# A change to a kernel

A Trainium2 kernel in raw Bass. Each change is traced through the code before it is run; then its result is given, and at the end why.

## The inputs

From the reference program:

~~~python
D_MODEL = 1024
BATCH = 1
SEQ = 2048
DEPTH = 1
PL_DIM = 256
MIX_WIDTH = D_MODEL
DIFF_WIDTH = MIX_WIDTH // 2
RWKV_WIDTH = MIX_WIDTH - DIFF_WIDTH
DIFF_HEAD_DIM = 64
DIFF_HEADS = DIFF_WIDTH // (2 * DIFF_HEAD_DIM)
RWKV_HEAD = 64
RWKV_HEADS = RWKV_WIDTH // RWKV_HEAD
D_DECAY_LORA = 64
D_AAA_LORA = 64
D_GATE_LORA = 160
IN_COLS = 3 * DIFF_WIDTH + 3 * RWKV_WIDTH
ROPE_THETA = 10000.0
Q_BLOCK = 128
NORM_EPS = 1e-6
SUBLN_EPS = 1e-5
GN_EPS = 64e-5
N_GROUPS = 4
EXPERTS_PER_GROUP = 8
N_EXPERTS = N_GROUPS * EXPERTS_PER_GROUP
TOP_K = 2
D_EXPERT = 512
MOE_BLOCK = 128
MAX_POS_OFFSET = 1024
kernel_name = "hymba_diffattn_rwkv7_hmoe_block"
~~~

The reference program's inputs, by name, type and shape:

~~~text
x: float32 [1, 2048, 1024]
p: float32 [1, 1, 2048, 256]
positions: int32 [1, 2048]
attn_norm_g: float32 [1, 1024]
w_in: float32 [1, 1024, 3072]
q_norm_g: float32 [1, 64]
k_norm_g: float32 [1, 64]
lambda_q1: float32 [1, 64]
lambda_k1: float32 [1, 64]
lambda_q2: float32 [1, 64]
lambda_k2: float32 [1, 64]
diff_out_g: float32 [1, 128]
mu_rkv: float32 [1, 3, 512]
mu_wag: float32 [1, 3, 1024]
w0: float32 [1, 512]
w_lora_a: float32 [1, 1024, 64]
w_lora_b: float32 [1, 64, 512]
a0: float32 [1, 512]
a_lora_a: float32 [1, 1024, 64]
a_lora_b: float32 [1, 64, 512]
g_lora_a: float32 [1, 1024, 160]
g_lora_b: float32 [1, 160, 512]
k_k: float32 [1, 512]
k_a: float32 [1, 512]
r_k: float32 [1, 8, 64]
gn_w: float32 [1, 512]
gn_b: float32 [1, 512]
w_out: float32 [1, 1024, 1024]
moe_norm_g: float32 [1, 1024]
w_group: float32 [1, 1024, 4]
w_expert_router: float32 [1, 4, 1024, 8]
w_gate: float32 [1, 32, 1024, 512]
w_up: float32 [1, 32, 1024, 512]
w_down: float32 [1, 32, 512, 1024]
w_pl: float32 [1, 256, 1024]
pl_norm_g: float32 [1, 1024]
pl_gate_norm_g: float32 [1, 1024]
w_pl_gate: float32 [1, 1024, 1024]
~~~

## The kernel

This version passes the check below. Parts that the changes do not touch are left out, as marked.

~~~python
import math
from contextlib import ExitStack, nullcontext
import numpy as np
import concourse.bass as bass
from concourse import mybir
F32 = mybir.dt.float32
I32 = mybir.dt.int32
BF16 = mybir.dt.bfloat16
U32 = mybir.dt.uint32
ALU = mybir.AluOpType
ACT = mybir.ActivationFunctionType
AX = mybir.AxisListType
P = 128
SEQ, D = 2048, 1024
TILES = SEQ // P
KD = D // P
QKV = 1536
RW = 512
# ... lines 19 to 21 left out
DH = 64
# ... lines 23 to 25 left out
BANK = 512
# ... lines 27 to 33 left out
def phase_project(nc, t, ident):
# ... lines 35 to 47 left out
    Z = {key: n for n, key in enumerate(order)}
    NAMES = (("zr",), ("q", "k"), ("v",), ("zk", "zv"))
    BANKS = 4
    def by_scalar(key):
        return key[0] in ("g", "q") or (key[0] == "v" and key[1] % 2 == 0)
    ACT_EV = {key: n + 1 for n, key in enumerate(k for k in order if by_scalar(k))}
    DVE_EV = {key: n + 1 for n, key in enumerate(k for k in order if not by_scalar(k))}
# ... lines 55 to 59 left out
    with ExitStack() as ctx:
        sb = lambda n, s, d=F32: ctx.enter_context(nc.sbuf_tensor(n, s, d))
# ... lines 62 to 139 left out
        def _(sp):
# ... lines 141 to 221 left out
            sp.wait_ge(ev_dve, DVE_EV[("a", TILES - 1)])
# ... lines 223 to 271 left out
        def _(act):
# ... lines 273 to 301 left out
            def evac(key):
                act.wait_ge(z_done, Z[key] + 1)
                wait_free_stage(act, key)
                n = STAGED[key]
                nc.scalar.copy(stage[n % Z_STAGES][:], pZ[:, Z[key] % BANKS, :]).then_inc(ev_act, 1)
                act.wait_ge(ev_act, ACT_EV[key])
                act.sem_inc(staged[n % Z_STAGES], 1)
            def lora_out(i):
                for name in ("w", "a"):
                    n = STAGED[(name, i)]
                    act.wait_ge(ev_dve, DVE_EV[(name, i)])
# ... lines 313 to 363 left out
            for i in range(TILES):
# ... lines 365 to 370 left out
                act.wait_ge(ev_dve, DVE_EV[("k", i)])
# ... lines 372 to 385 left out
        def _(dve):
# ... lines 387 to 405 left out
            def evac(key):
                n = STAGED[key]
                dve.wait_ge(z_done, Z[key] + 1)
                wait_free_stage(dve, key)
                bank = pZ[:, Z[key] % BANKS, :]
                if key[0] in ("w", "a"):
                    nc.vector.tensor_tensor(stage[n % Z_STAGES][:], bank, bias[:, ("w", "a").index(key[0]), :], ALU.add).then_inc(ev_dve, 1)
                else:
                    nc.vector.tensor_copy(stage[n % Z_STAGES][:], bank).then_inc(ev_dve, 1)
                    dve.wait_ge(ev_dve, DVE_EV[key])
                    dve.sem_inc(staged[n % Z_STAGES], 1)
            def evac_mixed(name, i):
                now, past = STAGED[(name, i)], STAGED[(name + "_past", i)]
                bank = pZ[:, Z[(name, i)] % BANKS, :]
# ... lines 420 to 424 left out
                nc.vector.tensor_tensor(stage[now % Z_STAGES][:], bank, stage[past % Z_STAGES][:], ALU.subtract).then_inc(ev_dve, 1)
                dve.wait_ge(ev_dve, DVE_EV[(name, i)])
# ... lines 427 to 505 left out
            def rotate(i):
# ... lines 507 to 514 left out
                half = [P, 32, h]
# ... lines 516 to 519 left out
                nc.vector.tensor_reduce(qss[:], qsq[:], AX.X, ALU.add).then_inc(qss_done, 1)
# ... lines 521 to 527 left out
                nc.vector.tensor_tensor(q3, q3, qrs[:].unsqueeze(2).broadcast_to([P, 16, DH]), ALU.mult).then_inc(rot_done, 1)
            for i in range(TILES):
                dve.wait_ge(z_done, Z[("k", i)] + 1)
                nc.vector.tensor_copy(qk[i % 2][:, BANK:D], pZ[:, Z[("k", i)] % BANKS, :]).then_inc(ev_dve, 1)
                dve.wait_ge(ev_dve, DVE_EV[("k", i)])
# ... lines 533 to 547 left out
        def _(pe):
# ... lines 549 to 555 left out
            def free_bank(key):
                n = Z[key] - BANKS
                if n >= 0:
                    if by_scalar(order[n]):
                        pe.wait_ge(ev_act, ACT_EV[order[n]])
                    else:
                        pe.wait_ge(ev_dve, DVE_EV[order[n]])
                return pZ[:, Z[key] % BANKS, :]
            def chunk(p, i, name, c):
                m = p * TILES + i
                bank = free_bank((name, i))
                for k in range(KD):
                    if i == 0 and k % KP == 0:
                        pe.wait_ge(w_low, W_ORDER.index(c) * W_PIECES + k // KP + 1)
# ... lines 570 to 658 left out
def phase_attention(nc, t, ident, ahead, spent=()):
# ... lines 660 to 681 left out
    with ExitStack() as ctx:
        sb = lambda n, s, d=F32: ctx.enter_context(nc.sbuf_tensor(n, s, d))
        sem = lambda n: t["semctx"].enter_context(nc.semaphore(n))
# ... lines 685 to 693 left out
        sums = [sb(f"prob_sums{s}", [P, 3, 2]) for s in range(2)]
# ... lines 695 to 704 left out
        consts = sem("B_consts"); half = sem("B_half"); gained = sem("B_gain"); lam_s = sem("B_lam_sum"); lam_e = sem("B_lam_exp")
# ... lines 706 to 717 left out
        def _(sp):
# ... lines 719 to 733 left out
            def load_ahead(i, n):
                name, src = (("sig", t["lo"][0]), ("a", t["lo"][1]), ("z", t["zn"]), ("rkv", t["zr"]))[n]
                sp.dma_start(ahead[name][i][:], src[i * P:(i + 1) * P, :]).then_inc(ahead["z_in"][i], 16)
            def load_params():
                for name in ("k_k", "k_a", "r_k"):
                    src = t[name].rearrange("h n -> (h n)") if name == "r_k" else t[name]
                    sp.dma_start(ahead[name][:], src.partition_broadcast(P)).then_inc(par_in, 16)
# ... lines 741 to 754 left out
        def _(pool):
# ... lines 756 to 762 left out
            def first_sums():
                z, rkv = ahead["z"][0], ahead["rkv"][0]
                pool.wait_ge(ahead["z_in"][0], 512)
                for c in (1, 0, 2):
                    cols = slice(c * RW, (c + 1) * RW)
# ... lines 768 to 786 left out
        def _(act):
# ... lines 788 to 816 left out
            def turned(n):
                for h, u in combined_beside(n):
                    copy_aT(h, u)
                    if u == 0 and h >= 1:
                        take_o(h - 1)
# ... lines 822 to 833 left out
        def _(dve):
            dve.wait_ge(consts, 1)
            nc.vector.tensor_copy(mask_h[:], mask[:])
            nc.vector.tensor_copy(ident_h[:], ident[:]).then_inc(half, 1)
# ... lines 838 to 843 left out
            nc.vector.tensor_reduce(lsum[:], lprod[:], AX.X, ALU.add).then_inc(lam_s, 1)
# ... lines 845 to 849 left out
            def maxima(n):
# ... lines 851 to 853 left out
                if c == 0:
                    nc.vector.tensor_reduce(now, scores_of(n, W[g][c]), AX.X, ALU.max, negate=True).then_inc(max_done, 1)
# ... lines 856 to 906 left out
        def _(pe):
            pe.wait_ge(half, 1)
# ... lines 909 to 971 left out
HV = 8
CK = 64
# ... lines 974 to 976 left out
class Events:
    def __init__(self, sem, names):
        self.sem, self.at = sem, {n: k + 1 for k, n in enumerate(names)}
        assert len(self.at) == len(names)
        self.n, self.seen = len(names), 0
    def value(self, name, step):
        return self.nth(self.at[name], step)
    def nth(self, k, step):
        return step * self.n + (self.n + k)
    def in_order(self, name):
        assert self.at[name] == self.seen % self.n + 1, (name, self.seen % self.n)
        self.seen += 1
# ... lines 989 to 1005 stand in the diff
QUARTER = P // 4
CHUNKS = (slice(0, CK), slice(CK, 2 * CK))
def bank_of(name):
    return MAIN_JOBS.index(name) % BANKS if name in MAIN_JOBS else BANKS + PREP_JOBS.index(name) % 2
def before_in_bank(name):
    k = PE_JOBS.index(name)
    for back, names in ((0, PE_JOBS[:k]), (1, PE_JOBS[k:])):
        same = [other for other in names if bank_of(other) == bank_of(name)]
        if same:
            return same[-1], back
def ahead_inputs(nc, ctx, top):
    sem = lambda n: ctx.enter_context(nc.semaphore(n))
    at = [top + k * KD * BANK * 4 for k in range(2)]
# ... lines 1019 to 1023 left out
def ahead_masks(nc, mixes, masks, ahead):
    right = lambda n, shape, d=F32: masks.enter_context(nc.sbuf_tensor(n, shape, d, side="right"))
    ahead["mix"] = [mixes.enter_context(nc.sbuf_tensor(f"d_mix{s}", [P, D], F32, side="right")) for s in range(2)]
# ... lines 1027 to 1032 left out
def make_masks(pool, ahead, made):
    cst, maskG, maskC, i64, ind, bits = (ahead[n] for n in ("cst", "maskG", "maskC", "i64", "ind", "bits"))
    pool.iota(bits[:, 0, :], pattern=[[0, CK]], base=0, channel_multiplier=1)
    pool.iota(bits[:, 1, :], pattern=[[1, CK]], base=0, channel_multiplier=0).then_inc(made, 1)
# ... lines 1037 to 1056 left out
def make_levels(nc, dve, ahead, made):
    bits, lv = ahead["bits"], ahead["lv"]
# ... lines 1059 to 1063 left out
    for b in range(len(LEVELS)):
# ... lines 1065 to 1069 left out
        nc.vector.tensor_tensor(lv[:, b, :], lv[:, b, :], bits[:, 1, :], ALU.mult)
        dve.drain()
def phase_rwkv(nc, t, ident, ahead):
    with ExitStack() as ctx:
        sb = lambda n, s, d=F32: ctx.enter_context(nc.sbuf_tensor(n, s, d))
        sem = lambda n: t["semctx"].enter_context(nc.semaphore(n))
        two = lambda n, s, d=F32: [sb(f"{n}{k}", s, d) for k in range(2)]
        z, rkv, sig, a = (ahead[n] for n in ("z", "rkv", "sig", "a")); g = two("c_g", [P, RW])
        k_k, k_a, r_k, kk0, cst, maskG, maskC, i64, ind, lv = (ahead[n] for n in ("k_k", "k_a", "r_k", "kk0", "cst", "maskG", "maskC", "i64", "ind", "lv"))
        gn_w = sb("c_gnw", [P, RW]); gn_b = sb("c_gnb", [P, RW])
        Pt = sb("c_P", [P, RW]); iP = sb("c_invP", [P, RW]); cumsb = sb("c_cum", [P, RW]); Pex = sb("c_Pex", [P, RW])
# ... lines 1081 to 1092 stand in the diff
        y = sb("c_y", [P, RW]); s1 = sb("c_s1", [P, HV]); s2 = sb("c_s2", [P, HV]); rsy = sb("c_rsy", [P, HV]); yo = sb("c_yo", [P, RW])
        tiny = sb("c_tiny", [P, HV])
        ps = ctx.enter_context(nc.psum_tensor("p_ring", [P, 8, BANK], F32))
        z_in = ahead["z_in"]; g_in = [sem(f"C_g_in{k}") for k in range(2)]; par = sem("C_params"); o_out = sem("C_out")
        cs_p = sem("C_zero_state"); passed = t["passed"] = sem("passed")
        PE = Events(sem("C_pe"), PE_JOBS); AC = Events(sem("C_act"), ACT_EV)
        DV = Events(sem("C_dve"), DVE_EV); PO = Events(sem("C_pool"), POOL_EV)
        block = ctx.enter_context(nc.Block())
        def bank(name):
            return ps[:, bank_of(name), :]
# ... lines 1103 to 1120 left out
        def _(sp):
            for dst, name in ((gn_w, "gn_w"), (gn_b, "gn_b")):
                sp.dma_start(dst[:], t[name].partition_broadcast(P)).then_inc(par, 16)
            def after(e, name, i):
                sp.wait_ge(e.sem, e.value(name, i))
# ... lines 1126 to 1128 left out
            def load_third(i, k, c, dst, name):
                if i >= TILES:
                    return load_w_out(i - TILES, k, c + (0 if name == "zn" else 3))
                p, cols = slice(k * QUARTER, (k + 1) * QUARTER), slice(c * RW, (c + 1) * RW)
                sp.dma_start(dst[i % 2][p, cols], t[name][i * P + k * QUARTER:i * P + (k + 1) * QUARTER, cols]).then_inc(z_in[i % 2], 16)
# ... lines 1134 to 1141 left out
            def store(i, k):
                p = slice(k * P // 2, (k + 1) * P // 2)
                sp.dma_start(t["mix"][(i - 1) * P + k * P // 2:(i - 1) * P + (k + 1) * P // 2, RW:2 * RW], yo[p, :]).then_inc(o_out, 16)
# ... lines 1145 to 1148 left out
            for i in range(TILES):
                after(PE, "pc", i - 1)
                after(PO, "ex", i - 1)
                for k, job in enumerate(("G3b", "G1b", "G2b", "Tr0")):
                    after(PE, job, i)
                    load_lora(i + 2, k, 0, sig)
                after(DV, "kp", i - 1)
                for k, job in enumerate(("X1a", "X1b", "Wa", "TX1a")):
                    after(PE, job, i)
                    load_third(i + 2, k, 1, z, "zn")
                for k, job in enumerate(("TX1b", "Wb", "Tr1", "X2a")):
# ... lines 1160 to 1177 stand in the diff
                        after(PE, job, i)
                        load_g(i, k)
                for k, job in enumerate(("X4b", "pc", "TX4a", "TX4b")):
                    after(PE, job, i)
                    load_third(i + 2, k, 2, z, "zn")
                after(PO, "bv", i - 1)
                after(DV, "bon", i - 1)
                after(AC, "vcopy", i - 1)
                for k, job in enumerate(("T0", "Tr4", "X5a", "X5b")):
                    after(PE, job, i)
                    load_third(i + 2, k, 2, rkv, "zr")
            sp.wait_ge(o_out, 32 * (TILES - 1))
            for s in range(2):
                sp.dma_start(ahead["mix"][s][:], t["mix"][s * P:(s + 1) * P, :]).then_inc(ahead["mix_in"][s], 16)
            for i in (TILES - 1, TILES):
                after(PO, "out", i)
                store(i, 0)
                store(i, 1)
            sp.wait_ge(o_out, 32 * (TILES + 1))
        @block.gpsimd
# ... lines 1198 to 1204 stand in the diff
                    if group(name) in what:
                        PO.in_order(name)
                        make().then_inc(PO.sem, 1)
                    else:
                        PO.in_order(name)
                        pool.drain().then_inc(PO.sem, 1)
                def mul(out, x0, x1, op=ALU.mult):
                    return lambda: pool.tensor_tensor(out, x0, x1, op)
                real = "prep" in what
                added = isinstance(i, int) and i < 0
                r_, k_, v_ = (slice(c * RW, (c + 1) * RW) for c in range(3))
# ... lines 1216 to 1223 left out
                if real:
                    pool.wait_ge(AC.sem, AC.value("cumsb", i))
                ev("ex", mul(cumsb[:], cumsb[:], sig[n][:], ALU.subtract))
                ev("rkv", pool.drain if added else mul(rkv[n][:, v_], rkv[n][:, v_], z[n][:, v_], ALU.add))
                pool.drain()
                ev("Rh", mul(Rh[:], rkv[n][:, r_], Pt[:]))
                if real:
                    pool.wait_ge(DV.sem, DV.value("kp", i))
                    pool.tensor_tensor(rk[:], rkv[n][:, r_], kp[:], ALU.mult)
                    pool.drain()
                ev("rk", mul(rk[:], rk[:], r_k[:]))
                if real:
# ... lines 1236 to 1249 stand in the diff
                    pool.tensor_tensor(tiny[:], s2[:], cst[:, 0, :], ALU.mult)
                    pool.drain()
                    pool.tensor_tensor(tiny[:], tiny[:], cst[:, 1, :], ALU.add)
                    pool.drain()
                ev("rsy", mul(rsy[:], tiny[:], cst[:, 2, :], ALU.pow))
                if "tail" in what:
                    pool.wait_ge(par, 16 * 2)
                    pool.wait_ge(DV.sem, DV.value("yn", i))
# ... lines 1258 to 1265 left out
                if real:
                    pool.wait_ge(DV.sem, DV.value("bon", i))
                ev("bv", lambda: pool.tensor_tensor(heads(bv[n][:]), heads(rkv[n][:, 2 * RW:3 * RW]), bon[:].unsqueeze(2).broadcast_to([P, HV, DH]), ALU.mult))
# ... lines 1269 to 1271 left out
        def _(act):
            def step(i, s, what, j):
                n = 1 - s
                def ev(name, make, *waits):
                    if group(name) in what:
                        for e, other in waits:
                            act.wait_ge(e.sem, e.value(other, i))
                        AC.in_order(name)
                        make().then_inc(AC.sem, 1)
                    else:
                        AC.in_order(name)
                        act.drain().then_inc(AC.sem, 1)
                def evac(name, out, src=None, waits=()):
                    b = bank(name)
                    ev(name, lambda: nc.scalar.copy(out, src(b) if src else b), (PE, name), *waits)
                def four(b):
                    return b.rearrange("p (h n) -> p h n", h=4)
                def narrow(b):
                    return b[:, 0:4 * CK].rearrange("p (h n) -> p h n", h=4)
                def tr(level):
                    evac(f"Tr{level}", TP[:].rearrange("p j c n -> p (j c n)"))
                def w_(f):
                    evac(f"W{f}", WU[:, half(f), :, :].rearrange("p h a d -> p h (a d)"), four)
# ... lines 1295 to 1301 stand in the diff
                w_("a")
                w_("b")
                tr(1)
                if "prep" in what:
                    act.wait_ge(PE.sem, PE.value("cum", i))
                    act.wait_ge(PO.sem, PO.value("Kh", i - 1)) if not (isinstance(i, int) and i < 0) else None
                    act.wait_ge(DV.sem, DV.value("Bh", i - 1)) if not (isinstance(i, int) and i < 0) else None
                    nc.scalar.activation(Pt[:], bank("cum"), ACT.Exp, scale=-DECAY)
                ev("P", lambda: nc.scalar.activation(iP[:], bank("cum"), ACT.Exp, scale=DECAY))
                ev("cumsb", lambda: nc.scalar.copy(cumsb[:], bank("cum")))
                x_(2, "a")
                x_(2, "b")
                ev("sqk", lambda: nc.scalar.activation(sq[:], kk0[:], ACT.Square), (PO, "kk0"))
                tr(2)
                x_(3, "a")
                x_(3, "b")
                evac("Y0", Y0[:])
                ev("Pex", lambda: nc.scalar.activation(Pex[:], cumsb[:], ACT.Exp, scale=-DECAY), (PO, "ex"))
                tr(3)
                x_(4, "a")
                x_(4, "b")
                ev("pc", lambda: nc.scalar.activation(pc[n][:], bank("pc")[:, 0:8].rearrange("p (a c) -> p a c", c=2), ACT.Exp, scale=-DECAY),
# ... lines 1324 to 1334 stand in the diff
        @block.vector
        def _(dve):
            dve.wait_ge(cs_p, 1)
            def step(i, s, what, j):
                n = 1 - s
                started = not (isinstance(i, int) and i < 0)
                def ev(name, make, *waits):
                    if group(name) in what:
                        for e, other in waits:
                            dve.wait_ge(e.sem, e.value(other, i))
                        if name[:2] in ("G3", "TX"):
                            dve.sem_inc(passed, 1)
                        DV.in_order(name)
                        make().then_inc(DV.sem, 1)
                    else:
                        DV.in_order(name)
                        dve.drain().then_inc(DV.sem, 1)
                def fill_T(name, level, f):
                    def make():
                        src = bank(name)[:, 0:4 * CK].rearrange("p (h n) -> p h n", h=4)
# ... lines 1355 to 1360 stand in the diff
                                                             maskC[:].rearrange("p k n -> p (k n)").unsqueeze(1).broadcast_to([P, 4, P]), ALU.mult),
                       (PE, name))
                if "main" in what:
                    dve.wait_ge(PO.sem, PO.value("T_init", i - 1))
                def state(c):
                    def make():
                        nc.vector.tensor_tensor(St[:], bank(f"S{c}")[:, 0:4 * DH].rearrange("p (a d) -> p a d", d=DH), NN[:, c, :, :], ALU.add)
                        dve.drain()
                        dst = S[n][1] if c == 0 else S[s][0]
                        return nc.vector.tensor_tensor(dst[:], St[:], pc[n][:, :, c:c + 1].broadcast_to([P, 4, DH]), ALU.mult)
                    ev(f"S{c}", make, (PE, f"S{c}"))
                for f in AB:
                    fill_T(f"G3{f}", 0, f)
                for f in AB:
                    masked(f"G1{f}", AR1, f)
                for f in AB:
                    masked(f"G2{f}", AR2, f)
                for f in AB:
                    fill_T(f"TX1{f}", 1, f)
                if "prep" in what:
                    dve.wait_ge(PO.sem, PO.value("kk0", i))
                    dve.wait_ge(z_in[n], nth(i + 1, j, 1) * 512 + 512)
# ... lines 1383 to 1397 stand in the diff
                    dve.drain()
                ev("ssk", lambda: nc.vector.tensor_scalar(ssk[:], ssk[:], 1e-24, None, ALU.max))
                state(0)
# ... lines 1401 to 1409 stand in the diff
                if "tail" in what:
                    dve.wait_ge(PO.sem, PO.value("out", i - 1))
# ... lines 1412 to 1418 stand in the diff
                dve.drain()
                def mean():
                    nc.vector.tensor_reduce(s1[:], heads(y[:]), AX.X, ALU.add)
                    dve.drain()
                    return nc.vector.tensor_scalar(s1[:], s1[:], 1.0 / DH, None, ALU.mult)
# ... lines 1424 to 1432 stand in the diff
        def _(pe):
            def step(i, s, what, j):
                n = 1 - s
                first = isinstance(i, int) and i < 0
                def ready(names, waits):
                    asked = list(waits)
                    for name in names:
                        last, back = before_in_bank(name)
# ... lines 1441 to 1448 left out
                def skipped(name):
# ... lines 1450 to 1452 left out
                    pe.drain().then_inc(PE.sem, 1)
                    return True
                def job(name, make, *waits):
                    if not skipped(name):
                        ready((name,), waits)
                        PE.in_order(name)
                        make(bank(name)).then_inc(PE.sem, 1)
                def two_jobs(names, make, *waits):
                    if skipped(names[0]):
                        skipped(names[1])
                        return
                    ready(names, waits)
                    for n_ in range(8):
                        for k, name in enumerate(names):
                            last = make(bank(name), k, n_)
                            if n_ == 7:
                                PE.in_order(name)
                                last.then_inc(PE.sem, 1)
                def each(name, hs, mm, *waits):
                    def make(b):
                        for h in hs:
                            last = mm(b, h)
                        return last
                    job(name, make, *waits)
                def chunked(name, hs, mm, *waits):
                    def make(b):
                        for h in hs:
                            for r in CHUNKS:
                                last = mm(b[r], h, r)
                        return last
                    job(name, make, *waits)
                def cols(b, h, w):
                    return b[:, h * w:(h + 1) * w]
                def at(h):
                    return slice(DH * (h % 2), DH * (h % 2) + DH)
# ... lines 1488 to 1501 left out
                def g12(name, kind):
                    def make(b, k, n_):
                        j, r, rows = n_ // 2, CHUNKS[n_ % 2], slice(DH * k, DH * k + DH)
                        return nc.tensor.matmul(b[r, j * P:(j + 1) * P], cT[s][rows, j, kind, r], cT[s][rows, j, 0:2, r], start=True, stop=True)
                    two_jobs((name + "a", name + "b"), make)
                def tr(level):
                    def make(b):
                        for p in range(4):
                            last = nc.tensor.transpose(b[:, p * P:(p + 1) * P], T[s][:, 2 * p:2 * p + 2, :].rearrange("p h n -> p (h n)"), ident[:])
                        return last
                    job(f"Tr{level}", make, (DV, "G3b" if level == 0 else f"TX{level}b", 0))
                def x_(level, f):
                    r = CHUNKS[AB.index(f)]
                    each(f"X{level}{f}", range(HV), lambda b, h: nc.tensor.matmul(cols(b[at(h)], h // 2, CK), AR1[s][r, h, 0, :], T[s][r, h, :], start=True, stop=True),
                         (DV, "G1b" if level == 1 else f"TX{level - 1}b", 0))
                def tx(level, f):
# ... lines 1518 to 1537 stand in the diff
                    for r in CHUNKS:
                        last = nc.tensor.matmul(cols(b[r], h, DH), AR2[n][r, h, 1, :], V[n][r, h * DH:(h + 1) * DH], start=False, stop=True)
# ... lines 1540 to 1546 stand in the diff
                def d_(b, h, r):
                    return nc.tensor.matmul(cols(b, h, DH), AR2[s][r, h, 0, :], V[s][r, h * DH:(h + 1) * DH], start=True, stop=True)
                def t_(p):
                    def make(b):
                        for k, src in enumerate((AD[n][:, 0, 2 * p:2 * p + 2, :].rearrange("p h d -> p (h d)"), Rh[:, p * P:(p + 1) * P], Bh[n][:, p * P:(p + 1) * P], Kh[n][:, p * P:(p + 1) * P])):
                            last = nc.tensor.transpose(b[:, k * P:(k + 1) * P], src, ident[:])
                        return last
                    job(f"T{p}", make, (DV, "Ah", 0), (PO, "Kh", 0))
                each("G3a", hs_of("a"), g3, (AC, "T3", 1))
                each("G3b", hs_of("b"), g3)
                g12("G1", 2)
                def level(l):
                    tr(l - 1); x_(l, "a"); x_(l, "b")
                def filled(l):
# ... lines 1561 to 1572 stand in the diff
            for i in range(1, TILES - 1):
                step(i, i % 2, {"main", "tail", "prep"}, None)
            step(TILES - 1, 1, {"main", "tail"}, None)
            step(TILES, 0, {"tail"}, None)
def half(f):
    return slice(AB.index(f), HV, 2)
def hs_of(f):
    return range(AB.index(f), HV, 2)
# ... lines 1581 to 1635 left out
def phase_out(nc, t, ident, logits, emb, ahead):
    with ExitStack() as ctx:
        sb = lambda n, s, d=F32: ctx.enter_context(nc.sbuf_tensor(n, s, d))
        sem = lambda n: t["semctx"].enter_context(nc.semaphore(n))
# ... lines 1640 to 1656 left out
        def _(sp):
# ... lines 1658 to 1669 left out
            def step(i, s):
# ... lines 1671 to 1674 left out
                sp.dma_start(t["y"][bass.ds(i * 2 * P + BLOCKS // 2 * P, 2 * P), :].rearrange("(b p) n -> p b n", p=P),
                             zeros[:].unsqueeze(1).broadcast_to([P, 2, D])).then_inc(z_out, 16)
# ... lines 1677 to 1702 left out
        def _(act):
# ... lines 1704 to 1709 left out
            for n in range(4):
                half, ks = slice(n // 2 * BANK, (n // 2 + 1) * BANK), slice(n % 2 * 4, n % 2 * 4 + 4)
                act.wait_ge(s_w[n // 2], 32 * 16)
                split_high(nc, w2[0][:, ks, half], w_sb[n // 2][:, ks, :]).then_inc(w_high, 1)
# ... lines 1714 to 1731 left out
        def _(dve):
# ... lines 1733 to 1739 left out
            def copy_logits(i):
                dve.wait_ge(lg_psum, i + 1)
                nc.vector.tensor_copy(logits[:, bass.ds(i, 1), :], p_l[:, 0:GROUPS + EXPERTS].unsqueeze(1)).then_inc(lg_sb, 1)
            for n in range(4):
                half, ks = slice(n // 2 * BANK, (n // 2 + 1) * BANK), slice(n % 2 * 4, n % 2 * 4 + 4)
                dve.wait_ge(w_high, n + 1)
                split_low(nc, w2[1][:, ks, half], w_sb[n // 2][:, ks, :], w2[0][:, ks, half]).then_inc(w_low, 1)
                if n == 0:
                    copy_mT(0, 0)
            def step(i, s):
# ... lines 1750 to 1756 left out
                for h in range(2):
                    dve.wait_ge(out_done, i * 2 + (h + 1))
                    half = slice(h * BANK, (h + 1) * BANK)
                    nc.vector.tensor_tensor(x1[s][:, half], p_o[:, h, :], x[s][:, half], ALU.add).then_inc(x1_half[h], 1)
# ... lines 1761 to 1831 left out
def phase_route(nc, t, logits, wts, dest, ids, tab, ends, order, wgu, wd, gu_in, up_in, dn_in, emb, ident, rows_of):
    with ExitStack() as ctx:
        sb = lambda n, s, d=F32: ctx.enter_context(nc.sbuf_tensor(n, s, d))
        sem = lambda n: t["semctx"].enter_context(nc.semaphore(n))
# ... lines 1836 to 1843 left out
        before = sb("r_before", [P, P]); ones = sb("r_ones", [P, P])
# ... lines 1845 to 1896 left out
        def _(act):
            def turned(i):
                s = i % 2
                act.wait_ge(emb["pe"], PL_TURNED[i])
                if i >= 2:
                    act.wait_ge(emb["pe"], PL_DONE[i - 2])
                split_high(nc, pT[s][0][:].rearrange("p k n -> p (k n)"), p_pT[:, s, :])
                if i >= 2:
                    act.wait_ge(emb["low"], i)
                nc.scalar.copy(pT_raw[s], p_pT[:, s, :]).then_inc(emb["act"], 1)
# ... lines 1907 to 1972 left out
        def _(dve):
# ... lines 1974 to 1988 left out
            tt(gex[:], logits[:, :, 0:GROUPS], gmax[:, :, 0:1].broadcast_to(s4), ALU.subtract).then_inc(s_gm, 1)
# ... lines 1990 to 2009 left out
            tt(diff[:].unsqueeze(2), emax[:, :, 1:2], emax[:, :, 0:1], ALU.subtract).then_inc(s_d, 1)
# ... lines 2011 to 2072 left out
            v.tensor_scalar(cols[:, 2:3], cols[:, 2:3], last_turn[:, 0:1], None, ALU.min).then_inc(s_cols, 1)
# ... lines 2074 to 2125 left out
def phase_experts(nc, t, ident, ids, tab, ends, order, wgu, wd, gu_in, up_in, dn_in, w_plg, fin, emb, rows_of, y_out):
    with ExitStack() as ctx:
        sb = lambda n, s, d=F32: ctx.enter_context(nc.sbuf_tensor(n, s, d))
        sem = lambda n: t["semctx"].enter_context(nc.semaphore(n))
# ... lines 2130 to 2145 left out
        def _(sp):
# ... lines 2147 to 2170 left out
            for half in range(2):
                sp.dma_start(w_plg[:, half], t["w_pl_gate"][:, half * BANK:(half + 1) * BANK].rearrange("(k p) n -> p k n", p=P)).then_inc(s_plg, 16)
# ... lines 2173 to 2332 left out
        def _(pe):
# ... lines 2334 to 2347 left out
            def gate_up(i):
# ... lines 2349 to 2351 left out
                for g in range(8):
# ... lines 2353 to 2355 left out
                    bank = (p_g, p_u)[g // 4]
# ... lines 2357 to 2383 left out
    sb = lambda n, s: t["semctx"].enter_context(nc.sbuf_tensor(n, s, F32))
    sem = lambda n: t["semctx"].enter_context(nc.semaphore(n))
# ... lines 2386 to 2391 left out
def phase_final(nc, t, ident, wq, wq_at, wts, dest, fin, emb, ends, y_out):
    with ExitStack() as ctx:
        sb = lambda n, s, d=F32: ctx.enter_context(nc.sbuf_tensor(n, s, d))
        sem = lambda n: t["semctx"].enter_context(nc.semaphore(n))
# ... lines 2396 to 2486 left out
        def _(act):
# ... lines 2488 to 2507 left out
            def turned(i):
                act.wait_ge(emb["pe"], PL_TURNED[i])
                if i >= EARLY + 2:
                    act.wait_ge(emb["pe"], PL_DONE[i - 2])
                split_high(nc, pT[i % 2][0][:].rearrange("p k n -> p (k n)"), p_pT[:, i % 2, 0:PL]).then_inc(emb["act"], 1)
# ... lines 2513 to 2665 left out
        sb = lambda n, s, d=F32: ctx.enter_context(nc.sbuf_tensor(n, s, d))
# ... lines 2667 to 2733 left out
~~~

## The check

Each version is built for the chip and then run in the instruction-level simulator with its race detector on. The run must end, and the outputs must be finite and agree with the reference within bounds. A version can fail by a data race, a semaphore race, a deadlock, NaN or inf, wrong values, a read of memory that it has not written, or a refusal by the build. The simulator fills memory that was never written with NaN and refuses most reads of bytes that still belong to an earlier tile.

## Change 1, to the kernel above

~~~diff
--- before.py
+++ after.py
@@ -989,17 +989,17 @@
 AB = "ab"
 PE_JOBS = ["cum", "G3a", "G3b", "G1a", "G1b", "G2a", "G2b",
            "Tr0", "X1a", "X1b", "Wa", "TX1a", "TX1b", "Wb",
-           "Tr1", "X2a", "X2b", "MN0", "MN1", "TX2a", "TX2b",
-           "Tr2", "X3a", "X3b", "S0", "RT0", "RT1", "TX3a", "TX3b", "Y0", "S1", "Ya", "Yb",
+           "Tr1", "X2a", "X2b", "MR0", "MR1", "NN", "TX2a", "TX2b",
+           "Tr2", "X3a", "X3b", "S0", "TX3a", "TX3b", "Y0", "S1", "Ya", "Yb",
            "Tr3", "X4a", "X4b", "pc", "TX4a", "TX4b", "T0",
-           "Tr4", "X5a", "X5b", "T1", "D", "TX5a", "TX5b", "T2", "T3", "Tr5"]
+           "Tr4", "X5a", "X5b", "T1", "D", "TX5a", "TX5b", "T2", "T3"]
 PREP_JOBS = ("cum", "pc", "T0", "T1", "T2", "T3")
-TAIL = ("Wa", "Wb", "MN0", "MN1", "RT0", "RT1", "Y0", "S0", "S1", "Ya", "Yb", "sqy", "s1", "yc", "s2", "yn", "ysum", "rsy", "out")
+TAIL = ("Wa", "Wb", "MR0", "MR1", "NN", "Y0", "S0", "S1", "Ya", "Yb", "sqy", "s1", "yc", "s2", "yn", "ysum", "rsy", "out")
 PREP = PREP_JOBS + ("P", "cumsb", "Pex", "sqk", "vcopy", "kp", "ssk", "kkn", "Ah", "Bh", "bon", "T_init", "rkv", "kk0", "rsk", "ex", "b", "Kh", "Rh", "rk", "bv")
 ACT_EV = ["Tr0", "X1a", "X1b", "Wa", "Wb", "Tr1", "P", "cumsb", "X2a", "X2b", "sqk", "Tr2", "X3a", "X3b", "Y0", "Pex",
-          "Tr3", "X4a", "X4b", "pc", "Tr4", "sqy", "X5a", "X5b", "T0", "T1", "T2", "T3", "Tr5", "vcopy", "D"]
-DVE_EV = ["G3a", "G3b", "G1a", "G1b", "G2a", "G2b", "TX1a", "TX1b", "kp", "TX2a", "TX2b", "MN0", "MN1", "ssk", "S0", "TX3a", "TX3b",
-          "bon", "RT0", "RT1", "kkn", "S1", "Ya", "Yb", "Bh", "Ah", "TX4a", "TX4b", "s1", "yc", "s2", "TX5a", "TX5b", "yn"]
+          "Tr3", "X4a", "X4b", "pc", "Tr4", "sqy", "T0", "T1", "TX5a", "TX5b", "T2", "T3", "vcopy", "D"]
+DVE_EV = ["G3a", "G3b", "G1a", "G1b", "G2a", "G2b", "TX1a", "TX1b", "kp", "MR0", "MR1", "NN", "TX2a", "TX2b", "ssk", "S0", "TX3a", "TX3b",
+          "bon", "kkn", "S1", "Ya", "Yb", "Bh", "Ah", "TX4a", "TX4b", "s1", "yc", "X5a", "X5b", "s2", "yn"]
 POOL_EV = ["kk0", "ex", "rkv", "Rh", "rk", "rsk", "T_init", "b", "Kh", "rsy", "bv", "out"]
 MAIN_JOBS = [n for n in PE_JOBS if n not in PREP_JOBS]
 BANKS = 6
@@ -1081,12 +1081,12 @@
         sq = sb("c_sq", [P, RW]); kp = sb("c_kp", [P, RW]); kkn = sb("c_kkn", [P, RW]); bb = sb("c_b", [P, RW])
         rk = sb("c_rkp", [P, RW]); bon = sb("c_bon", [P, HV]); ssk = sb("c_ssk", [P, HV]); rsk = sb("c_rsk", [P, HV])
         AD = two("c_AD", [P, 2, HV, DH])
-        Bh = two("c_Bh", [P, RW]); Kh = two("c_Kh", [P, RW]); Rh = sb("c_Rh", [P, RW]); V = two("c_V", [P, RW]); bv = two("c_bv", [P, RW])
+        BA = two("c_BA", [P, 3 * HV, DH]); Kh = two("c_Kh", [P, RW]); Rh = sb("c_Rh", [P, RW]); V = two("c_V", [P, RW]); bv = two("c_bv", [P, RW])
         cT = two("c_cT", [P, 4, 4, P])
         pc = two("c_pc", [P, 4, 2])
-        AR1 = two("c_AR1", [P, HV, 2, CK]); AR2 = two("c_AR2", [P, HV, 2, CK])
+        Bh = [b[:, 0:HV, :].rearrange("p h d -> p (h d)") for b in BA]; AR1 = [b[:, HV:3 * HV, :].rearrange("p (h k) n -> p h k n", k=2) for b in BA]; AR2 = two("c_AR2", [P, HV, 2, CK])
         T = two("c_T", [P, HV, CK])
-        TT = two("c_TT", [P, HV, CK]); TP = sb("c_TP", [P, 4, 2, CK]); X = sb("c_X", [P, 2, 4, CK])
+        TT = two("c_TT", [P, HV, CK]); TP = sb("c_TP", [P, 4, 2, CK]); X = sb("c_X", [P, 2, 4, CK]); IX = sb("c_one_plus_X", [P, 2, 4, CK])
         WU = sb("c_WU", [P, HV, 2, DH]); RpT = sb("c_RpT", [P, 4, P]); Y0 = sb("c_Y0", [P, RW])
         MT = sb("c_MT", [P, 2, 4, DH]); NN = sb("c_NN", [P, 2, 4, DH]); St = sb("c_Stmp", [P, 4, DH])
         S = [two(f"c_S{k}", [P, 4, DH]) for k in range(2)]
@@ -1160,18 +1160,18 @@
                     after(PE, job, i)
                     load_third(i + 2, k, 1, rkv, "zr")
                 after(PO, "Kh", i - 1)
-                for k, job in enumerate(("X2b", "MN1", "TX2a", "TX2b")):
+                for k, job in enumerate(("X2b", "MR1", "NN", "TX2b")):
                     after(PE, job, i)
                     load_lora(i + 2, k, 1, a)
                 for k, job in enumerate(("Tr2", "X3a", "X3b", "S0")):
                     after(PE, job, i)
                     load_third(i + 2, k, 0, z, "zn")
-                for k, job in enumerate(("RT1", "TX3a", "TX3b", "Y0")):
+                for k, job in enumerate(("TX3a", "TX3b", "Y0", "S1")):
                     after(PE, job, i)
                     load_third(i + 2, k, 0, rkv, "zr")
                 if i >= 2:
                     after(PO, "out", i - 1)
-                    for k, job in enumerate(("S1", "Yb")):
+                    for k, job in enumerate(("Ya", "Yb")):
                         after(PE, job, i)
                         store(i - 1, k)
                     for k, job in enumerate(("Tr3", "X4a")):
@@ -1198,7 +1198,9 @@
         def _(pool):
             for k in range(2):
                 pool.memset(S[k][0][:], 0.0)
-            pool.tensor_copy(tiny[:], cst[:, 0, :]).then_inc(cs_p, 1)
+            pool.tensor_copy(IX[:].rearrange("p c h n -> p (c h) n"), i64[:].unsqueeze(1).broadcast_to([P, HV, CK]))
+            pool.tensor_copy(tiny[:], cst[:, 0, :])
+            pool.drain().then_inc(cs_p, 1)
             def step(i, s, what, j):
                 n = 1 - s
                 def ev(name, make):
@@ -1236,14 +1238,14 @@
                     pool.wait_ge(DV.sem, DV.value("ssk", i))
                 ev("rsk", mul(rsk[:], ssk[:], cst[:, 2, :], ALU.pow))
                 if real:
-                    pool.wait_ge(PE.sem, PE.value("Tr5", i - 1)) if not (isinstance(i, int) and i < 0) else None
+                    pool.wait_ge(PE.sem, PE.value("X5b", i - 1)) if not (isinstance(i, int) and i < 0) else None
                     pool.sem_inc(passed, 1)
                 ev("T_init", lambda: pool.tensor_copy(T[n][:], i64[:].unsqueeze(1).broadcast_to([P, HV, CK])))
                 if real:
                     pool.wait_ge(DV.sem, DV.value("kkn", i))
                 ev("b", mul(bb[:], kkn[:], a[n][:]))
                 if real:
-                    pool.wait_ge(PE.sem, PE.value("MN1", i))
+                    pool.wait_ge(PE.sem, PE.value("NN", i))
                 ev("Kh", mul(Kh[n][:], kp[:], iP[:]))
                 if "tail" in what:
                     pool.wait_ge(DV.sem, DV.value("s2", i))
@@ -1295,7 +1297,9 @@
                 def x_(level, f):
                     evac(f"X{level}{f}", X[:, AB.index(f), :, :], narrow)
                 def t_(p):
-                    evac(f"T{p}", cT[n][:, p, :, :], lambda b: b.rearrange("p (k n) -> p k n", k=4), ((DV, "RT1"),))
+                    evac(f"T{p}", cT[n][:, p, :, :], lambda b: b.rearrange("p (k n) -> p k n", k=4), ((DV, "MR1"),))
+                def turned(f):
+                    evac(f"TX5{f}", TT[s][:, half(f), :], narrow)
                 tr(0)
                 x_(1, "a")
                 x_(1, "b")
@@ -1324,11 +1328,12 @@
                    (PE, "pc"), (DV, "S1"))
                 tr(4)
                 ev("sqy", lambda: nc.scalar.activation(sq[:], y[:], ACT.Square), (DV, "yc"))
-                x_(5, "a")
-                x_(5, "b")
-                for p in range(4):
-                    t_(p)
-                evac("Tr5", TT[s][:], lambda b: b.rearrange("p (h n) -> p h n", h=HV))
+                t_(0)
+                t_(1)
+                turned("a")
+                turned("b")
+                t_(2)
+                t_(3)
                 ev("vcopy", lambda: nc.scalar.copy(V[n][:], rkv[n][:, 2 * RW:3 * RW]), (PO, "rkv"), (PE, "Y0"))
                 evac("D", AD[s][:, 1, :, :], heads)
             steps(act, step)
@@ -1355,6 +1360,12 @@
                         m = lv[:, level, :].unsqueeze(1).broadcast_to([P, 4, CK])
                         return nc.vector.copy_predicated(T[s][:, half(f), :], m, src)
                     ev(name, make, (PE, name))
+                def add_to_one(f):
+                    def make():
+                        src = bank(f"X5{f}")[:, 0:4 * CK].rearrange("p (h n) -> p h n", h=4)
+                        m = lv[:, 5, :].unsqueeze(1).broadcast_to([P, 4, CK])
+                        return nc.vector.copy_predicated(IX[:, AB.index(f), :, :], m, src)
+                    ev(f"X5{f}", make, (PE, f"X5{f}"))
                 def masked(name, dst, f):
                     ev(name, lambda: nc.vector.tensor_tensor(dst[s][:, half(f), :, :].rearrange("p h k n -> p h (k n)"),
                                                              bank(name).rearrange("p (h n) -> p h n", h=4),
@@ -1383,15 +1394,15 @@
                     nc.vector.scalar_tensor_tensor(kp[:], a[n][:], -1.0, k_a[:], ALU.add, ALU.mult)
                     dve.drain()
                 ev("kp", lambda: nc.vector.scalar_tensor_tensor(kp[:], kp[:], 1.0, rkv[n][:, RW:2 * RW], ALU.add, ALU.mult))
+                for c, r in enumerate(CHUNKS):
+                    def mr():
+                        b = bank(f"MR{c}").rearrange("p (a k d) -> p a k d", k=2, d=DH)
+                        nc.vector.tensor_tensor(MT[:, c, :, :], b[:, :, 0, :], i64[:].unsqueeze(1).broadcast_to([P, 4, DH]), ALU.add)
+                        return nc.vector.tensor_tensor(RpT[:, :, r], b[:, :, 1, :], cT[n][:, :, 1, r], ALU.add)
+                    ev(f"MR{c}", mr, (PE, f"MR{c}"))
+                ev("NN", lambda: nc.vector.tensor_copy(NN[:].rearrange("p c a d -> p (c a d)"), bank("NN")), (PE, "NN"))
                 for f in AB:
                     fill_T(f"TX2{f}", 2, f)
-                for c in range(2):
-                    def mn():
-                        b = bank(f"MN{c}")
-                        nc.vector.tensor_tensor(MT[:, c, :, :], b[:, 0:4 * DH].rearrange("p (a d) -> p a d", d=DH),
-                                                i64[:].unsqueeze(1).broadcast_to([P, 4, DH]), ALU.add)
-                        return nc.vector.tensor_copy(NN[:, c, :, :], b[:, 4 * DH:8 * DH].rearrange("p (a d) -> p a d", d=DH))
-                    ev(f"MN{c}", mn, (PE, f"MN{c}"))
                 if "prep" in what:
                     dve.wait_ge(AC.sem, AC.value("sqk", i))
                     nc.vector.tensor_reduce(ssk[:], heads(sq[:]), AX.X, ALU.add)
@@ -1401,9 +1412,6 @@
                 for f in AB:
                     fill_T(f"TX3{f}", 3, f)
                 ev("bon", lambda: nc.vector.tensor_reduce(bon[:], heads(rk[:]), AX.X, ALU.add), (PO, "rk"))
-                for c, r in enumerate(CHUNKS):
-                    ev(f"RT{c}", lambda: nc.vector.tensor_tensor(RpT[:, :, r], bank(f"RT{c}")[:, 0:4 * CK].rearrange("p (a n) -> p a n", a=4),
-                                                                 cT[n][:, :, 1, r], ALU.add), (PE, f"RT{c}"))
                 ev("kkn", lambda: nc.vector.tensor_tensor(heads(kkn[:]), heads(kk0[:]), rsk[:].unsqueeze(2).broadcast_to([P, HV, DH]), ALU.mult),
                    (PO, "rsk"))
                 state(1)
@@ -1412,7 +1420,7 @@
                 for f in AB:
                     ev(f"Y{f}", lambda: nc.vector.tensor_tensor(heads(y[:])[:, half(f), :], bank(f"Y{f}")[:, 0:4 * DH].rearrange("p (h n) -> p h n", h=4),
                                                                 heads(Y0[:])[:, half(f), :], ALU.add), (PE, f"Y{f}"), (AC, "Y0"))
-                ev("Bh", lambda: nc.vector.tensor_tensor(Bh[n][:], bb[:], iP[:], ALU.mult), (PO, "b"), (PE, "MN1"))
+                ev("Bh", lambda: nc.vector.tensor_tensor(Bh[n][:], bb[:], iP[:], ALU.mult), (PO, "b"), (PE, "NN"))
                 ev("Ah", lambda: nc.vector.scalar_tensor_tensor(AD[n][:, 0, :, :], heads(kkn[:]), -1.0, heads(Pex[:]), ALU.mult, ALU.mult), (AC, "Pex"), (PE, "Wb"))
                 for f in AB:
                     fill_T(f"TX4{f}", 4, f)
@@ -1424,9 +1432,9 @@
                 ev("s1", mean)
                 dve.drain()
                 ev("yc", lambda: nc.vector.tensor_tensor(heads(y[:]), heads(y[:]), s1[:].unsqueeze(2).broadcast_to([P, HV, DH]), ALU.subtract))
+                for f in AB:
+                    add_to_one(f)
                 ev("s2", lambda: nc.vector.tensor_reduce(s2[:], heads(sq[:]), AX.X, ALU.add), (AC, "sqy"))
-                for f in AB:
-                    fill_T(f"TX5{f}", 5, f)
                 ev("yn", lambda: nc.vector.tensor_tensor(heads(y[:]), heads(y[:]), rsy[:].unsqueeze(2).broadcast_to([P, HV, DH]), ALU.mult), (PO, "rsy"))
             steps(dve, step)
         @block.tensor
@@ -1518,20 +1526,23 @@
                     def make(b):
                         for h in hs_of(f):
                             for c, r in enumerate(CHUNKS):
-                                last = nc.tensor.matmul(cols(b[r], h // 2, CK), TP[at(h), h // 2, c, :], X[at(h), c, h // 2, :], start=True, stop=True)
+                                pair = (TP[at(h), h // 2, c, :], X[at(h), c, h // 2, :]) if level < 5 else (IX[at(h), c, h // 2, :], TP[at(h), h // 2, c, :])
+                                last = nc.tensor.matmul(cols(b[r], h // 2, CK), *pair, start=True, stop=True)
                         return last
-                    job(f"TX{level}{f}", make, (AC, f"X{level}b", 0), (AC, f"Tr{level - 1}", 0))
+                    job(f"TX{level}{f}", make, (AC if level < 5 else DV, f"X{level}b", 0), (AC, f"Tr{level - 1}", 0))
                 def w_(f):
                     chunked(f"W{f}", hs_of(f), lambda b, h, r: nc.tensor.matmul(cols(b, h // 2, P), TT[n][r, h, :], AD[n][r, :, h, :], start=True, stop=True),
                             (AC, "D", 1))
-                def mn(b, c, h):
-                    r, o, col, hc = CHUNKS[c], at(h), (h // 2) * DH, slice(h * DH, h * DH + DH)
-                    nc.tensor.matmul(b[o, col:col + DH], WU[r, h, 0, :], Bh[n][r, hc], start=True, stop=True)
-                    nc.tensor.matmul(b[o, 4 * DH + col:4 * DH + col + DH], Bh[n][r, hc], WU[r, h, 1, :], start=True, stop=False)
-                    return nc.tensor.matmul(b[o, 4 * DH + col:4 * DH + col + DH], Kh[n][r, hc], V[n][r, hc], start=False, stop=True)
-                def rt(b, c, h):
-                    r = CHUNKS[c]
-                    return nc.tensor.matmul(b[at(h), (h // 2) * CK:(h // 2 + 1) * CK], WU[r, h, 0, :], AR1[n][r, h, 1, :], start=True, stop=True)
+                def mr(b, c, h):
+                    r, col = CHUNKS[c], (h // 2) * 2 * DH
+                    return nc.tensor.matmul(b[at(h), col:col + 2 * DH], WU[r, h, 0, :], BA[n][r, h:2 * h + 10:h + 9, :], start=True, stop=True)
+                def nn(b):
+                    for h in range(HV):
+                        for c, r in enumerate(CHUNKS):
+                            out, hc = b[at(h), (c * 4 + h // 2) * DH:(c * 4 + h // 2 + 1) * DH], slice(h * DH, h * DH + DH)
+                            nc.tensor.matmul(out, Bh[n][r, hc], WU[r, h, 1, :], start=True, stop=False)
+                            last = nc.tensor.matmul(out, Kh[n][r, hc], V[n][r, hc], start=False, stop=True)
+                    return last
                 def y0(b, h):
                     for r in CHUNKS:
                         nc.tensor.matmul(cols(b[r], h, DH), AR1[n][r, h, 1, :], WU[r, h, 1, :], start=True, stop=False)
@@ -1540,7 +1551,7 @@
                     return last
                 def s_(c):
                     each(f"S{c}", range(HV), lambda b, h: nc.tensor.matmul(b[at(h), (h // 2) * DH:(h // 2 + 1) * DH], MT[at(h), c, h // 2, :], S[n][c][at(h), h // 2, :], start=True, stop=True),
-                         (DV, f"MN{c}", 0), *(((DV, "S0", 0),) if c else ((DV, "S1", 1),)))
+                         (DV, "NN", 0), *(((DV, "S0", 0),) if c else ((DV, "S1", 1),)))
                 def y_(b, k, n_):
                     j, c, rows = n_ // 2, n_ % 2, slice(DH * k, DH * k + DH)
                     return nc.tensor.matmul(cols(b[CHUNKS[c]], j, DH), RpT[rows, j, CHUNKS[c]], S[n][c][rows, j, :], start=True, stop=True)
@@ -1561,12 +1572,11 @@
                     tx(l, "a"); tx(l, "b")
                 g12("G2", 3)
                 level(1); w_("a"); filled(1); w_("b")
-                level(2); two_jobs(("MN0", "MN1"), mn, (AC, "Wb", 0)); filled(2)
-                level(3); s_(0); two_jobs(("RT0", "RT1"), rt); filled(3)
-                each("Y0", range(HV), y0); s_(1); two_jobs(("Ya", "Yb"), y_, (DV, "RT1", 0), (DV, "S0", 0))
+                level(2); two_jobs(("MR0", "MR1"), mr, (AC, "Wb", 0)); job("NN", nn); filled(2)
+                level(3); s_(0); filled(3)
+                each("Y0", range(HV), y0); s_(1); two_jobs(("Ya", "Yb"), y_, (DV, "MR1", 0), (DV, "S0", 0))
                 level(4); job("pc", chunk_ends); filled(4); t_(0)
                 level(5); t_(1); chunked("D", range(HV), d_, (DV, "G2b", 0), (AC, "vcopy", 1)); filled(5); t_(2); t_(3)
-                chunked("Tr5", range(HV), lambda b, h, r: nc.tensor.matmul(cols(b, h, CK), T[s][r, h, :], i64[r, :], start=True, stop=True), (DV, "TX5b", 0))
             step(-1, 1, {"prep"}, None)
             pe.wait_ge(cs_p, 1)
             step(0, 0, {"main", "prep"}, None)
~~~

### Trace

1. Hunks in order.
 - Lists: MN0, MN1, RT0, RT1 and Tr5 go; MR0, MR1 and NN come. X5a/X5b move from ACT_EV to DVE_EV, and TX5a/TX5b from DVE_EV to ACT_EV.
 - Buffers: `BA` [P,24,64] holds Bh and AR1 as views; `IX` [P,2,4,64] is new.
 - SP: the pacing jobs of two load groups and the store are renamed.
 - Pool: IX is set to identities, and a drain carries `cs_p`. T_init waits on X5b, Kh on NN.
 - ACT: T0..T3 wait on MR1; `turned` writes TT[s] from TX5.
 - DVE: `add_to_one`, `mr` and the NN copy are added; MN, RT and the level-5 fill go; Bh waits on NN.
 - PE: `tx` has a level-5 form, `mr` and `nn` are new, Tr5 is gone, and the S and Y waits change.

2. Do `in_order` lists match the code?
 - PE issues Tr1 X2a X2b MR0 MR1 NN TX2a TX2b Tr2 X3a X3b S0 TX3a TX3b Y0 S1 Ya Yb, then Tr3 … T0, Tr4 X5a X5b T1 D TX5a TX5b T2 T3: the list.
 - ACT ends Tr4, sqy, T0, T1, TX5a, TX5b, T2, T3, vcopy, D: the list.
 - DVE runs kp, MR0, MR1, NN, TX2a/b, ssk, S0, TX3a/b, bon, kkn, S1, Ya, Yb, Bh, Ah, TX4a/b, s1, yc, X5a, X5b, s2, yn: the list. All three agree.

3. Banks. MAIN_JOBS has 42 names, index mod 6:
 - 0: G3a Tr0 Wb NN S0 Yb Tr4
 - 1: G3b X1a Tr1 TX2a TX3a Tr3 X5a
 - 2: G1a X1b X2a TX2b TX3b X4a X5b
 - 3: G1b Wa X2b Tr2 Y0 X4b D
 - 4: G2a TX1a MR0 X3a S1 TX4a TX5a
 - 5: G2b TX1b MR1 X3b Ya TX4b TX5b
 
 Prep jobs use 6 and 7. `ready` takes the previous user from `before_in_bank`; the lines choosing its evacuating engine are left out. Every main name is in exactly one of ACT_EV and DVE_EV, so a choice by membership is well defined.

4. Does `h:2*h+10:h+9` pick the right rows? Indices are h and 2h+9. Bh head h is row h; AR1[h,1] is row 8+2h+1 = 2h+9. At h=0 these are 0 and 9; h=3: 3, 15; h=7: 7, 23 with stop 24, inside 24 rows. The moving operand is [64,2,64] into 128 columns, the form `g12` already uses. Col = (h//2)*128 ends at 512, one bank. The DVE split "p (a k d)" gives k=0 for MT and k=1 for RpT, the old products. Each instruction has one PSUM input.

5. NN accumulation. The columns are (c*4+h//2)*64, at most 512, matching "p c a d". The Trainium skill's PSUM page says a starting matmul clears the written-bits of the whole bank on the quadrants it writes. Each pair `start=True, stop=False` then `start=False` is adjacent, so no group is open when the next start comes. Sound.

6. Is the level-5 algebra equal? Old: T's level-5 block takes T·X, then Tr5 transposes. New: `(IX[...], TP[...])` gives IXᵀ·Tᵀ = (T·IX)ᵀ. IX is identity plus X under mask 5. T before level 5 is block-diagonal in two 32-blocks, so T·(masked X) is the masked T·X if lv 5 selects the off-diagonal block, as the halving scheme implies; the lines making lv are left out. X's rows sit at `at(h)`, chunk in dim 1, so IX has X's layout. The mask row on partitions must repeat every 64; the T fills already use it for both chunks. Output goes to b[r] at column h//2, and `turned` writes TT[s][:, half(f)]: Tr5's layout. Entries of IX off the mask keep their initial 1 or 0 for ever.

7. IX's first bytes. Pool's `tensor_copy(IX…)` of i64, then `pool.drain().then_inc(cs_p, 1)`. DVE has `dve.wait_ge(cs_p, 1)`, PE has `pe.wait_ge(cs_p, 1)` before step 0. The first PE read is TX5a of step 0, after X5b on DVE. In step -1 X5 and TX5 only drain. Written before read.

8. IX and TP reuse. X5a of step 1 on DVE waits for PE X5a of step 1, issued after TX5b of step 0; the skill's TensorE page says matmuls complete in program order. Tr0 of the next step rewrites TP after PE Tr0, also after TX5b. TX5 waits (DV, X5b) and (AC, Tr4). Covered.

9. T buffer. With Tr5 gone, the last reader of T[s] is X5b. Pool waits `PE.value("X5b", i - 1)`; Tr4 precedes it, and the last fill TX4b is awaited by X5. At i=0 the value is step -1's drain count. Closed.

10. TT: W reads TT[n] after (AC, D, 1); D follows TX5a/TX5b on ACT. ACT's rewrite of TT[s] waits for PE TX5, after W of the step before.

11. Does moving s2 behind X5 expose `sq`? The removed chain was s2, TX5b, Tr5, ACT. The next ACT write is sqk of step i+1, behind ACT's Tr0 evacuation, which needs PE Tr0, which waits (DV, G3b) of step i+1, issued on DVE after s2 and yn. It is still ordered while main runs; in step 16 sqk is skipped. In the other direction sqy waits yc, which follows ssk.

12. Buffers around MR/NN.
 - MT, RpT: DVE writes wait on PE MR, behind S1 and Yb of the previous step.
 - S0 waits (DV, NN), which follows MR0 and MR1, so MT is covered; Ya/Yb wait MR1 and S0.
 - NN is read in `state` behind PE S0, which waited for DV NN.
 - cT[n]: ACT T0..T3 wait MR1, its last reader.
 - Bh[n] and Kh[n] are rewritten after PE NN, and MR is earlier still.
 - V[n] waits Y0, after NN.
 - AR1[s] is rewritten by G1 of a later step, after PE G1, behind MR and Y0. Y0's read of AR1[n] beside the Bh[n] write touches other rows of BA.
 - WU: MR waits (AC, Wb); the next Wa evacuation is behind Y0.

13. Deadlock? In a middle step such as 7, ACT: Tr4, sqy (needs yc), T0, T1, TX5a. TX5a needs PE TX5a, needing X5b on DVE, which needs yc and PE X5b only. PE's D needs the previous vcopy. T2 needs T0's evacuation, T3 needs T1's, both earlier on ACT. s2 needs sqy, before TX5 on ACT. The moved MR on DVE follows kp, which TX2 already followed. No cycle.

14. SP. "X2b, MR1, NN, TX2b", "TX3a, TX3b, Y0, S1" and "Ya, Yb" ascend in PE order, and `after(PO, ...)` stays. Skipped jobs still increment. The counts of z_in and o_out are unchanged.

15. `passed`: `name[:2] in ("G3", "TX")` no longer meets two level-5 fills per step, and X5 adds none. No printed line waits on `passed`; left-out lines might. The predicated copy into IX then sits directly behind its wait; no printed rule forbids that.

16. Space. BA is 6144 B, equal to Bh 2048 plus AR1 4096. The only growth is IX, 2048 B per partition. The total cannot be formed, since the ahead sizes are left out.

17. Forecast. No printed line gives a fault. The riskiest new access is PE's read of IX in TX5, closed by `(AC if level < 5 else DV, f"X{level}b", 0)` and the `cs_p` wait. What remains is the 2 KiB of space and any unseen use of `passed`. A pass is expected.

Verdict before the run: it passes the check (chance of passing: 83 in 100).

### Result

The version failed with a data race.

~~~text
PsumBankConflict: PSUM bank conflict (core 0): PE WRITE(p_ring) and the earlier PE WRITE(p_ring) both use PSUM bank 0, partitions 0-31, and nothing orders them: the earlier instruction is PE instruction #5033 and engine PE is only synchronized with PE instructions through #4995. PSUM collision: two Tensor Engine matmuls from different row tiles (stationary operands at SBUF partitions 0 and 64, tiling mode 64x64) write the same PSUM bank quadrant (partitions 0-63 and 0-63) without ordering. The PE array runs different row tiles of one tiling mode concurrently; on trn2 this is NRT error 1004 (PSUM_COLLISION) at 4 or more fp32 columns per matmul and silently wrong sums at 1-2 columns.
Prior Instruction I-15876 :  PE Matmult out=[dt.float32@p_ring_set:[[4096, 64], [1, 64]]] in=[dt.float32@c_V0_set:[[512, 64], [1, 64]], dt.float32@c_Kh0_set:[[512, 64], [1, 64]]] start_tensor_calc=False stop_tensor_calc=True tile_size=(64, 64) tile_position=(0, 0) 
Current Instruction I-15877 :  PE Matmult out=[dt.float32@p_ring_set+256:[[4096, 64], [1, 64]]] in=[dt.float32@c_WU_set+65600:[[1024, 64], [1, 64]], dt.float32@c_BA0_set+98304:[[1536, 64], [1, 64]]] start_tensor_calc=True stop_tensor_calc=False tile_size=(64, 64) tile_position=(64, 0) 
~~~

## Trying a fix

The message names two PE writes into bank 0, the bank of NN (index 18 mod 6). The prior one is head 0, chunk 0, V0 and Kh0 at partition 0. The current one is WU and BA0 at 65600 and 98304, partition 64: chunk 1 at column 256. In `nn` the inner loop changes c, hence the row tile, while `b[at(h)]` stays on partitions 0-63, and no wait separates the matmuls. Step 5 weighed only the written-bits. The old `mn` gave each chunk its own bank, as `mr` still does. The repair can give each row tile its own bank, or a completion wait between them. Two jobs, NN0 and NN, reuse the proven `two_jobs` form, and waits on NN keep meaning the last. Other printed jobs keep one row tile per bank and quadrant.

~~~diff
--- before.py
+++ after.py
@@ -990,14 +990,14 @@
 PE_JOBS = ["cum", "G3a", "G3b", "G1a", "G1b", "G2a", "G2b",
            "Tr0", "X1a", "X1b", "Wa", "TX1a", "TX1b", "Wb",
-           "Tr1", "X2a", "X2b", "MR0", "MR1", "NN", "TX2a", "TX2b",
+           "Tr1", "X2a", "X2b", "MR0", "MR1", "NN0", "NN", "TX2a", "TX2b",
            "Tr2", "X3a", "X3b", "S0", "TX3a", "TX3b", "Y0", "S1", "Ya", "Yb",
            "Tr3", "X4a", "X4b", "pc", "TX4a", "TX4b", "T0",
            "Tr4", "X5a", "X5b", "T1", "D", "TX5a", "TX5b", "T2", "T3"]
 PREP_JOBS = ("cum", "pc", "T0", "T1", "T2", "T3")
-TAIL = ("Wa", "Wb", "MR0", "MR1", "NN", "Y0", "S0", "S1", "Ya", "Yb", "sqy", "s1", "yc", "s2", "yn", "ysum", "rsy", "out")
+TAIL = ("Wa", "Wb", "MR0", "MR1", "NN0", "NN", "Y0", "S0", "S1", "Ya", "Yb", "sqy", "s1", "yc", "s2", "yn", "ysum", "rsy", "out")
 PREP = PREP_JOBS + ("P", "cumsb", "Pex", "sqk", "vcopy", "kp", "ssk", "kkn", "Ah", "Bh", "bon", "T_init", "rkv", "kk0", "rsk", "ex", "b", "Kh", "Rh", "rk", "bv")
 ACT_EV = ["Tr0", "X1a", "X1b", "Wa", "Wb", "Tr1", "P", "cumsb", "X2a", "X2b", "sqk", "Tr2", "X3a", "X3b", "Y0", "Pex",
           "Tr3", "X4a", "X4b", "pc", "Tr4", "sqy", "T0", "T1", "TX5a", "TX5b", "T2", "T3", "vcopy", "D"]
-DVE_EV = ["G3a", "G3b", "G1a", "G1b", "G2a", "G2b", "TX1a", "TX1b", "kp", "MR0", "MR1", "NN", "TX2a", "TX2b", "ssk", "S0", "TX3a", "TX3b",
+DVE_EV = ["G3a", "G3b", "G1a", "G1b", "G2a", "G2b", "TX1a", "TX1b", "kp", "MR0", "MR1", "NN0", "NN", "TX2a", "TX2b", "ssk", "S0", "TX3a", "TX3b",
           "bon", "kkn", "S1", "Ya", "Yb", "Bh", "Ah", "TX4a", "TX4b", "s1", "yc", "X5a", "X5b", "s2", "yn"]
 POOL_EV = ["kk0", "ex", "rkv", "Rh", "rk", "rsk", "T_init", "b", "Kh", "rsy", "bv", "out"]
@@ -1401,5 +1401,6 @@
                         return nc.vector.tensor_tensor(RpT[:, :, r], b[:, :, 1, :], cT[n][:, :, 1, r], ALU.add)
                     ev(f"MR{c}", mr, (PE, f"MR{c}"))
-                ev("NN", lambda: nc.vector.tensor_copy(NN[:].rearrange("p c a d -> p (c a d)"), bank("NN")), (PE, "NN"))
+                for c, name in enumerate(("NN0", "NN")):
+                    ev(name, lambda: nc.vector.tensor_copy(NN[:, c, :, :], bank(name)[:, 0:4 * DH].rearrange("p (a d) -> p a d", d=DH)), (PE, name))
                 for f in AB:
                     fill_T(f"TX2{f}", 2, f)
@@ -1537,11 +1538,8 @@
                     r, col = CHUNKS[c], (h // 2) * 2 * DH
                     return nc.tensor.matmul(b[at(h), col:col + 2 * DH], WU[r, h, 0, :], BA[n][r, h:2 * h + 10:h + 9, :], start=True, stop=True)
-                def nn(b):
-                    for h in range(HV):
-                        for c, r in enumerate(CHUNKS):
-                            out, hc = b[at(h), (c * 4 + h // 2) * DH:(c * 4 + h // 2 + 1) * DH], slice(h * DH, h * DH + DH)
-                            nc.tensor.matmul(out, Bh[n][r, hc], WU[r, h, 1, :], start=True, stop=False)
-                            last = nc.tensor.matmul(out, Kh[n][r, hc], V[n][r, hc], start=False, stop=True)
-                    return last
+                def nn(b, c, h):
+                    r, out, hc = CHUNKS[c], b[at(h), (h // 2) * DH:(h // 2 + 1) * DH], slice(h * DH, h * DH + DH)
+                    nc.tensor.matmul(out, Bh[n][r, hc], WU[r, h, 1, :], start=True, stop=False)
+                    return nc.tensor.matmul(out, Kh[n][r, hc], V[n][r, hc], start=False, stop=True)
                 def y0(b, h):
                     for r in CHUNKS:
@@ -1573,5 +1571,5 @@
                 g12("G2", 3)
                 level(1); w_("a"); filled(1); w_("b")
-                level(2); two_jobs(("MR0", "MR1"), mr, (AC, "Wb", 0)); job("NN", nn); filled(2)
+                level(2); two_jobs(("MR0", "MR1"), mr, (AC, "Wb", 0)); two_jobs(("NN0", "NN"), nn); filled(2)
                 level(3); s_(0); filled(3)
                 each("Y0", range(HV), y0); s_(1); two_jobs(("Ya", "Yb"), y_, (DV, "MR1", 0), (DV, "S0", 0))
~~~

NN0 takes bank 0 and NN bank 1, so chunk 0 and chunk 1 never write one bank without an evacuation between. MAIN_JOBS grows to 43 and later names shift by one bank; `before_in_bank` recomputes every predecessor, and DVE issues NN0 then NN in list order. The wrap makes G3a follow TX5b, evacuated before T3. No memory or semaphore is added. The remaining risks are a left-out use of the counts and a fault that the first stop hid. Chance of passing: 85 in 100.

The patched version passed the check.

The run confirms that the collision is gone and that the 43-name bank order passes; the patched version was not run on a chip. The patch cures the fault: each row tile of the NN job has its own bank. That a job waits for the evacuation of its bank's previous user rests on lines of `ready` that are left out; the run only bears it out. It gives up the single NN bank and single DVE copy, and keeps the rest of the change. The try's "Step 5 weighed only the written-bits" is false: that step also checked that the columns end at 512.

## Why change 1 failed

The deciding rule is in the message and in the Trainium skill's PSUM page: matmuls from different row tiles of one tiling mode may not write one bank and 32-partition quadrant at the same time, and software must order them. Disjoint columns do not help. Before the change, `two_jobs` sent chunk c of `mn` to bank `MN{c}`, so no bank saw a second row tile within the job.

A chip would be harmed: each write has 64 fp32 columns, and the message gives error 1004 from 4 columns up. The change itself was not run on a chip.

The trace in hindsight. Step 5 went wrong. It tested only the column layout and the accumulation flags ("Each pair … is adjacent, so no group is open when the next start comes. Sound.") and did not compare the stationary rows `r` with the output rows `at(h)`.

The neighbours show the safe forms: `chunked` and `y0` write `b[r]`, so the output partitions follow the row tile; `s_` uses `at(h)` on both sides; `tx` keeps one parity of h per job; `mr` keeps one c per bank. Step 3 placed NN in bank 0 correctly, and its 42 names recount right, but it checked only who used the bank before the job, not the writes within it. Step 8's completion in program order covers reads of SBUF operands; it does not license PSUM writes from different row tiles. Step 17 falls with step 5. In the patched version the pair NN0 and NN takes the form that `mr` already had.

To carry over. When matmul jobs are merged into one PSUM bank, compare the stationary operand's start partition across consecutive matmuls with the output quadrant: two row tiles of one tiling mode writing one bank and quadrant need an ordering between them or separate banks or quadrants, even at disjoint columns.
